# A change to a kernel

A Trainium2 kernel in raw Bass. Each change is traced through the code before it is run; then its result is given, and at the end why.

## The inputs

From the reference program:

~~~python
D_MODEL = 1024
BATCH = 1
SEQ = 1024
DEPTH = 1
DEC_BATCH = 1
DEC_SEQ = 1024
PAST_LEN = 128
MIX_W = D_MODEL
POOL_W = MIX_W // 2
N_POOL = 4
POOL_GROUP = POOL_W // N_POOL
POOL_WINDOWS = (2, 4, 8, 16)
HEAD_DIM = 64
N_HEADS = (MIX_W - POOL_W) // HEAD_DIM
N_KV = 2
GROUP = N_HEADS // N_KV
Q_W = N_HEADS * HEAD_DIM
KV_W = N_KV * HEAD_DIM
IN_W = POOL_W + Q_W + 2 * KV_W
AX_DIM = HEAD_DIM // 2
ROPE_THETA = 10000.0
GRID_W = 64
Q_BLOCK = 128
D_FF = ((8 * D_MODEL // 3 + 255) // 256) * 256
PLE_DIM = 256
EPS = 1e-6
kernel_name = "hybrid_pool_gqa_axial_encoder"
_drawn_inputs = setup_inputs
def setup_inputs(seed: int = 0) -> dict:
    key = jax.random.key(seed)
    ks = jax.random.split(key, 24)
    f32 = jnp.float32
    def nrm(k, shape, scale):
        return jax.random.normal(k, shape, f32) * scale
    def gain(k, shape):
        return 1.0 + 0.05 * jax.random.normal(k, shape, f32)
    return {
        "x_prompt": nrm(ks[0], (BATCH, SEQ, D_MODEL), 1.0),
        "x_sample": nrm(ks[1], (DEC_BATCH, DEC_SEQ, D_MODEL), 1.0),
        "p_prompt": nrm(ks[2], (DEPTH, BATCH, SEQ, PLE_DIM), 1.0),
        "p_sample": nrm(ks[3], (DEPTH, DEC_BATCH, DEC_SEQ, PLE_DIM), 1.0),
        "ln_mix_pre": gain(ks[4], (DEPTH, D_MODEL)),
        "ln_mix_post": gain(ks[5], (DEPTH, D_MODEL)),
        "w_in": nrm(ks[6], (DEPTH, D_MODEL, IN_W), D_MODEL ** -0.5),
        "pool_w": nrm(ks[7], (DEPTH, N_POOL, POOL_GROUP, POOL_GROUP), POOL_GROUP ** -0.5),
        "pool_scale": gain(ks[8], (DEPTH, POOL_W)),
        "q_norm": gain(ks[9], (DEPTH, HEAD_DIM)),
        "k_norm": gain(ks[10], (DEPTH, HEAD_DIM)),
        "w_out": nrm(ks[11], (DEPTH, MIX_W, D_MODEL), MIX_W ** -0.5),
        "ln_ffn_pre": gain(ks[12], (DEPTH, D_MODEL)),
        "ln_ffn_post": gain(ks[13], (DEPTH, D_MODEL)),
        "w_gate": nrm(ks[14], (DEPTH, D_MODEL, D_FF), D_MODEL ** -0.5),
        "w_up": nrm(ks[15], (DEPTH, D_MODEL, D_FF), D_MODEL ** -0.5),
        "w_down": nrm(ks[16], (DEPTH, D_FF, D_MODEL), D_FF ** -0.5),
        "w_ple_proj": nrm(ks[17], (DEPTH, PLE_DIM, D_MODEL), PLE_DIM ** -0.5),
        "w_ple_gate": nrm(ks[18], (DEPTH, D_MODEL, D_MODEL), D_MODEL ** -0.5),
        "b_ple_gate": nrm(ks[19], (DEPTH, D_MODEL), 0.02),
    }
def setup_inputs(seed=0):
    import zlib
    import numpy as np
    out = dict(_drawn_inputs(seed))
    spreads = {}
    factors = {'q_norm': 8.0, 'k_norm': 8.0, 'b_ple_gate': 29.053}
    for name, (base, spread) in spreads.items():
        noise = np.random.default_rng([zlib.crc32(name.encode()), seed]).standard_normal(out[name].shape)
        drawn = base * np.exp(spread * noise) if base else spread * noise
        out[name] = __import__('jax').numpy.asarray(drawn.astype(out[name].dtype))
    for name, factor in factors.items():
        out[name] = (out[name] * factor).astype(out[name].dtype)
    return out
~~~

## The kernel

This version passes the check below. Parts that the changes do not touch are left out, as marked.

~~~python
import itertools
from collections import namedtuple
from contextlib import ExitStack
import numpy as np
import concourse.bass as bass
from concourse import mybir
F32 = mybir.dt.float32
F32R = mybir.dt.float32r
BF16 = mybir.dt.bfloat16
ALU = mybir.AluOpType
ACT = mybir.ActivationFunctionType
AX = mybir.AxisListType
P = 128
D = 1024
SEQ = 1024
NSEQ = 2
KT = D // P
NT = SEQ // P
POOL_W = 512
NPOOL = 4
WINDOWS = (2, 4, 8, 16)
PAD = 8
HD = 64
NH = 8
# ... lines 25 to 29 left out
GRID_W = 64
# ... lines 31 to 35 left out
NCH = NSEQ * SEQ // CH
NP = 7
CHAIN = (0, 1, 2, 3, 0, 2, 3)
OPENS = (True, True, True, True, False, False, False)
CLOSES = (False, True, False, False, True, True, True)
# ... lines 41 to 48 stand in the diff
    out = []
# ... lines 50 to 63 stand in the diff
    counts = [0]
    for u in UNITS:
        counts.append(counts[-1] + ((0, 1, 1)[k] if not u.down else (1, 1, 2)[k] if u.part == LASTP else 0))
# ... lines 67 to 74 left out
def fill_pieces(f):
    nk = UNITS[FIRST_OF[f]].nk
    return [(k, min(2, nk - k)) for k in range(0, nk, 2)]
USES = []
for _f in (0, 5):
    USES += [("piece", 0)] * (NP * len(fill_pieces(_f)))
    if _f == 5:
        POST_SQ = len(USES)
# ... lines 83 to 106 left out
        return self.base + self.count
def misc_schedule():
# ... lines 109 to 128 stand in the diff
NCONST = 9
def encoder_layer(nc, x, xt, p, ident_d, cos_d, sin_d, edge_d, g_mix_pre, g_mix_post, w_in, pool_w,
                  pool_scale, q_norm, k_norm, w_out, g_ffn_pre, g_ffn_post, w_gate, w_up, w_down,
                  w_proj, w_pgate, b_pgate, y):
    x1t_d = nc.dram_tensor("x1_turned", (NCH, P, KT, CH), F32, kind="Internal").ap()
    h2f_d = nc.dram_tensor("h2_forms", (NSEQ, P, NP, KG, CH), F32, kind="Internal").ap()
    fff_d = nc.dram_tensor("ff_forms", (NSEQ, P, NP, NJ, 2, CH), F32, kind="Internal").ap()
    f_d = nc.dram_tensor("f_turned", (NSEQ, P, KT, SEQ), F32, kind="Internal").ap()
# ... lines 137 to 142 stand in the diff
        def sem(name):
            return top.enter_context(nc.semaphore(name))
        def sb(stack, name, shape, dt=F32):
            return stack.enter_context(nc.sbuf_tensor(name, shape, dt))
        ps = top.enter_context(nc.psum_tensor("ps", [P, 8, 512], F32))
        pair = lambda b: ps[:, b:b + 2, :].rearrange("p b n -> p (b n)")
# ... lines 149 to 159 left out
        def alone(e):
            e.sem_inc(waited[e], 1)
# ... lines 162 to 166 left out
        one = ExitStack()
# ... lines 168 to 170 left out
        keys = sb(one, "keys", [P, NSEQ, NKV, 2, SEQ], F32R)
        values = sb(one, "values", [P, NSEQ * NT, NKV, 2, HD], F32R)
        heads = sb(one, "heads", [P, NT, NH, HD])
        chan = sb(one, "chan", [P, NPOOL, SEQ + 2 * PAD])
        poolw = sb(one, "poolw", [P, 2, NPOOL, P], F32R)
        edge = sb(one, "edge", [P, NPOOL, 2, PAD])
# ... lines 177 to 185 stand in the diff
        gqk = sb(s_a, "gqk", [P, 2, HD])
        gin = sb(s_a, "gin", [P, KT])
# ... lines 188 to 190 left out
        qtok = sb(s_a, "qtok", [P, NH, HD])
        tmp_a = sb(s_a, "tmp_a", [P, NH, HD])
        tmp_b = sb(s_a, "tmp_b", [P, NH, HD])
# ... lines 194 to 197 left out
        ktok = sb(s_a, "ktok", [P, NKV, HD])
        ubuf = sb(s_a, "ubuf", [P, 2, NPOOL, P])
        qbuf = sb(s_a, "qbuf", [P, 2, NH, HD])
        s_a.close()
        WRAW = KG * NP * 2 * CH + 2 * CH
        s_c = ExitStack()
        prob = sb(s_c, "prob", [P, 2, SEQ])
# ... lines 205 to 213 stand in the diff
        mt_hl = sb(s_c, "mt_hl", [P, 2, 512], F32R)
        atb = sb(s_c, "atb", [P, 2, 512])
        plb = sb(s_c, "plb", [P, 2, 512])
        s_c.close()
        one.close()
# ... lines 219 to 243 left out
        two = ExitStack()
# ... lines 245 to 293 left out
        S = {n: sem(n) for n in (
# ... lines 295 to 309 left out
            "proj_done", "sig_done", "prod_done", "y_ready", "y_st0", "y_st1",
            "x2_hi", "x2_split", "x2_free", "fb_in", "xb_in0", "xb_in1", "sq_done0", "fx_done",
# ... lines 312 to 318 stand in the diff
                 "fs_in5": ("first_in", 16 + 16 * (NH // 2)),
                 "chan_in": ("pw_raw", 16), "q_back": ("first_in", 16),
                 **{f"ct_in{b}": (f"u_st{b}", 8 * NT) for b in range(2)},
                 **{f"at_out{b}": (f"q_st{b}", 8 * NT) for b in range(2)},
                 **{f"pl_out{b}": (f"xa_in{b}", 16 * NT) for b in range(2)}}
        def on(name):
            return S[later[name][0]]
        def at_least(name, n):
            return on(name), later[name][1] + n
# ... lines 328 to 356 left out
            return strips[:, k]
        def out_place(k):
# ... lines 359 to 364 stand in the diff
        @block.sync
        def _(sp):
# ... lines 367 to 370 left out
            def rows_in(n):
                sp.dma_start(xs_a[:], x[n]).then_inc(S["xs_in"], 16)
# ... lines 373 to 395 left out
            def second_out(n):
# ... lines 397 to 400 left out
                sp.dma_start(q_d[t], qbuf[:, b].rearrange("p h d -> p (h d)")).then_inc(S[f"q_st{b}"], 16)
            sp.wait_ge(S["x_sum"], 1)
            rows_in(1)
            for n in range(2, NSEQ * NT):
                sp.wait_ge(S["ht_split"], n - 1)
                turned_in(n)
                sp.wait_ge(S["x_sum"], n)
# ... lines 408 to 413 left out
            for b in range(2):
                sp.wait_ge(S[f"u_st{b}"], 16 * (NT // 2))
# ... lines 416 to 425 stand in the diff
                sp.dma_start(c_d[s, :, k, half * 512:(half + 1) * 512], plb[:, half]).then_inc(on(f"pl_out{half}"), 16)
            def mixed_in(n):
# ... lines 428 to 455 stand in the diff
            for k in range(6, KT):
                out_strip(k)
            mixed_in(1)
            sp.dma_start(gpost[:], g_mix_post.partition_broadcast(P)).then_inc(S["gains_in"], 16)
            with nc.allow_non_contiguous_dma(reason="gain columns, loaded once"):
                sp.dma_start(gffn[:], g_ffn_pre.rearrange("(k p) -> p k", p=P)).then_inc(S["gains_in"], 16)
            residual_rows(0)
# ... lines 463 to 469 stand in the diff
                sp.wait_ge(S["x1_out"], n + 1)
                sp.dma_start(x1t_d[c, :, :, o:o + P], x1t[:]).then_inc(S["x1_stored"], 16)
            def store_forms(pair):
                s, o, b = pair // (NT // 2), pair % (NT // 2) * P, pair % 2
                sp.wait_ge(S["h2_forms"], pair + 1)
                for m, rows in ((0, h2a[:, b, 0:KG]), (5, h2a[:, b, KG:KT]), (3, h2b[:, b, KG:KT]),
                                (1, forms[:, b, 0]), (2, forms[:, b, 1]), (4, forms[:, b, 2]),
                                (6, forms[:, b, 3])):
                    sp.dma_start(h2f_d[s, :, m, :, o:o + P], rows).then_inc(S[f"h2_st{b}"], 16)
            def weights_in(u, m):
                if u.n:
                    before = 2 * u.n + m - 3
                    if before >= 0:
                        sp.wait_ge(S["w_split"], NP * (before // 2) + (NP if before % 2 else 3))
# ... lines 484 to 490 stand in the diff
                    else:
                        c0 = (u.j + NJ * nh) * P
                        for x, w in enumerate((w_gate, w_up)):
                            sp.dma_start(gate_view(u, m)[:, nh, x],
                                         w[m * KG * P:(m + 1) * KG * P, c0:c0 + P]
                                         .rearrange("(k p) n -> p k n", p=P)).then_inc(landed, 16)
            def stage_in(use, src):
                kind, n = USES[max(use - 3, POST_SQ - 1)]
                if kind == "piece":
# ... lines 500 to 503 left out
                sp.dma_start(dst.rearrange("p (k n) -> p k n", n=src.shape[2]), src)\
                    .then_inc(S[f"stg_in{use % 3}"], 16)
# ... lines 506 to 512 stand in the diff
                        .then_inc(on(f"op_in{i}"), 16)
# ... lines 514 to 516 left out
            def piece_in(f, q):
                i, n = divmod(q, len(fill_pieces(f)))
# ... lines 519 to 523 left out
                elif f:
                    sp.wait_ge(*at_least(f"fhi_out{q - 3}", hi_landed(q - 3, HI_USES * NG)))
# ... lines 526 to 529 left out
                    sp.wait_ge(S["mix_done"], 2 * (NSEQ * NT - 1))
                sp.dma_start(fill_slot(q).rearrange("p (k n) -> p k n", n=CH), h2f_d[f // 5, :, FORM[i], k:k + size, :])\
# ... lines 532 to 538 stand in the diff
                for k in range(3):
                    sp.wait_ge(*at_least(f"fhi_out{k}", hi_landed(k, HI_USES * (NG * s + pairs))))
            def ff_rows(u, at, forms, e):
                return fff_d[u.seq, :, at:at + forms, u.j, e, :]
            def hi_out(u, r):
                n = NG * u.seq + u.j
# ... lines 545 to 551 left out
                sp.dma_start(ff_rows(u, at, forms, e), src.bitcast(F32)).then_inc(on(f"fhi_out{slot}"), 16)
            def lo_out(u, r):
                n = NG * u.seq + u.j
                sp.wait_ge(S["f_lo"], 4 * n + r + 1)
                if r == 0:
                    sp.dma_start(ff_rows(u, 0, 1, 1), g11[:].unsqueeze(1)).then_inc(S["g11_out"], 16)
                else:
                    sp.dma_start(ff_rows(u, (0, 3, 1)[r], 2, 1), ev[:, r]).then_inc(S[f"ev_out{r}"], 16)
            def ahead_in(n, src):
                use = PLE_USE + n
                if n < 3:
                    sp.wait_ge(*at_least(f"fhi_out{n}", hi_landed(n, HI_USES * NG * NSEQ)))
# ... lines 564 to 582 left out
            def proj_in(m):
# ... lines 584 to 586 left out
                else:
                    sp.wait_ge(*at_least("ps_split", m - 1))
                sp.dma_start(praw[:, m % 2].rearrange("p (k n) -> p k n", n=P),
                             w_proj[:, n * P:(n + 1) * P].rearrange("(k p) n -> p k n", p=P))\
                    .then_inc(on(f"pr_in{m % 2}"), 16)
# ... lines 592 to 755 left out
        def _(pool):
            step = Signal(S["step_g"])
            def go(ins):
                step.by(ins)
                pool.wait_ge(step.sem, step.value)
                alone(pool)
            nc.gpsimd.memset(chan[:], 0.0).then_inc(S["pads_set"], 1)
            stage_end(pool)
            def windows(job):
# ... lines 765 to 768 left out
                if job >= NH:
                    pool.wait_ge(*at_least("chan_in", 16 * (grp + 1)))
# ... lines 771 to 791 left out
                go(nc.gpsimd.tensor_tensor(s[:, at:at + PAD], s[:, at:at + PAD],
                                           edge[:, grp, hf, :], ALU.mult))
                go(nc.gpsimd.tensor_scalar(s[:, 8:520], s[:, 8:520], 1.0 / w, None, ALU.mult))
                go(nc.gpsimd.tensor_tensor(m[:, 8:520], s[:, 8:520],
                                           u[:, PAD + t0:PAD + t0 + 512], ALU.subtract))
                if job >= 1:
                    pool.wait_ge(S["misc_done"], MISC[("pool", job - 1)] + 1)
                    alone(pool)
                go(nc.gpsimd.tensor_copy(mt_hl[:, 0, :], m[:, 8:520]))
# ... lines 801 to 810 stand in the diff
                    alone(pool)
                pool.wait_ge(S["misc_done"], MISC[("q", h - 1, half if h > 1 else 1)] + 1)
                alone(pool)
                rows = heads[:, 4 * half:4 * half + 4, h % NH, :]
                go(nc.gpsimd.tensor_copy(qh[:, half, :, 0, :].bitcast(F32R), rows))
                nc.gpsimd.tensor_tensor(qh[:, half, :, 1, :], rows, qh[:, half, :, 0, :],
                                        ALU.subtract).then_inc(S["qh_ready"], 1)
# ... lines 818 to 829 left out
            def sums(u, which):
                n = u.n
                s0, s1 = sum_block(u, 0), sum_block(u, 1)
                if which == 0:
# ... lines 834 to 836 left out
                    ins = nc.gpsimd.tensor_tensor(s0, raw_block(u, 0, 0), raw_block(u, 1, 0), ALU.subtract)
                elif which == 1:
# ... lines 839 to 842 left out
                    ins = nc.gpsimd.tensor_tensor(s1, raw_block(u, 1, 1), s0, ALU.subtract)
                elif which == 2:
                    ins = nc.gpsimd.tensor_tensor(raw_block(u, 1, 0), raw_block(u, 1, 0), raw_block(u, 1, 1),
                                                  ALU.add)
                else:
                    pool.wait_ge(S["w_split"], NP * n + 2)
                    ins = nc.gpsimd.tensor_tensor(s1, raw_block(u, 0, 1), s1, ALU.subtract)
                ins.then_inc(S["w_sums"], 1)
            def forms_of(u, which):
                n = NG * u.seq + u.j
                if which == 0:
                    pool.wait_ge(S["ff_done"], 4 * n + 3)
                    ins = nc.gpsimd.tensor_tensor(ev[:, 1, 1], ev[:, 1, 0], ev[:, 2, 0], ALU.subtract)
                elif which == 1:
                    pool.wait_ge(S["t_done"], 4 * n + 1)
                    ins = nc.gpsimd.tensor_tensor(ev[:, 2, 0], ev[:, 2, 0], g11[:], ALU.subtract)
                elif which == 2:
                    pool.wait_ge(S["t_done"], 4 * n + 2)
                    ins = nc.gpsimd.tensor_tensor(ev[:, 2, 1], ev[:, 1, 0], ev[:, 2, 0], ALU.subtract)
                else:
                    pool.wait_ge(S["ff_done"], 4 * n + 4)
                    pool.wait_ge(S["t_done"], 4 * n + 3)
                    ins = nc.gpsimd.tensor_tensor(ev[:, 0, 1], ev[:, 0, 0], ev[:, 2, 1], ALU.subtract)
                ins.then_inc(S["t_done"], 1)
            def add_base(u, which):
                pool.wait_ge(S["b_sum"], u.n + 1)
                t = acc[:, acc_at(u, (0, 2, 3)[which])]
                nc.gpsimd.tensor_tensor(t, t, ev[:, 0], ALU.add).then_inc(S["acc_sum"], 1)
# ... lines 871 to 924 left out
        def _(pe):
            def mm(out, lhs, rhs, start, stop):
                return nc.tensor.matmul(out, lhs, rhs, start=start, stop=stop)
            def turn(out, src):
                return nc.tensor.transpose(out, src, ident[:])
# ... lines 930 to 939 left out
            def columns(n, part):
# ... lines 941 to 981 left out
            def misc(key):
                pe.wait_ge(S["misc_free"], MISC[key])
            def turn_q(h, half):
                misc(("q", h, half))
                pe.wait_ge(S["qh_ready"], h * 2 + half + 1)
                for t in range(4):
                    last = turn(ps[:, 7, t * P:(t + 1) * P], qh[:, half, t].rearrange("p a d -> p (a d)"))
                last.then_inc(S["misc_done"], 1)
            def scores(s):
# ... lines 991 to 993 left out
                if u % 4 == 0:
                    pe.wait_ge(S["misc_free"], MISC[("q", h, u // 4)] + 1)
# ... lines 996 to 1010 left out
            def pv(hc, j):
                h, b = hc // 2, hc % 2
                pe.wait_ge(S["p_split"], 2 * (4 * hc + 3) + j // 2 + 1)
                if j == 0 and hc >= 1:
                    pe.wait_ge(S["o_out"], hc)
                for kt in (2 * j, 2 * j + 1):
                    for e in range(2):
                        last = mm(ps[:, 6, :],
                                  values[:, h // NH * NT + kt, h % NH // GROUP].rearrange("p a d -> p (a d)"),
# ... lines 1020 to 1043 stand in the diff
            scores(0)
            scores(1)
            for s in range(NSTEP):
                h, u = s // NT, s % NT
                if s + 2 < NSTEP:
                    scores(s + 2)
                turn_p(s, 0)
# ... lines 1051 to 1072 stand in the diff
                for m, (a, b) in enumerate(((0, 0), (0, 1), (1, 0))):
                    last = mm(ps[:, 1 + 2 * s + c, :], ct[s][:, a, k, :],
# ... lines 1075 to 1090 left out
            def turn_scale(n):
                pe.wait_ge(S["x1_scale"], n + 1)
                pe.wait_ge(S["h2_out"], n)
                turn(ps[:, 7, 0:P], rows_r[:]).then_inc(S["h2_turned"], 1)
# ... lines 1095 to 1106 left out
            def product(u, i, between=None):
                st, chain = NP * u.n + i, CHAIN[i]
                pe.wait_ge(S["w_split"], st + 1)
                if FIRST_OF[u.fill] == u.n:
                    if u.down:
                        pe.wait_ge(*at_least(f"op_in{i}", 16 * (4 * u.seq + u.part + 1)))
                    else:
                        pe.wait_ge(S["op_split"], NP * u.seq + i + 1)
# ... lines 1115 to 1206 left out
        def _(act):
            copy = lambda out, src, **k: nc.scalar.activation(out, src, ACT.Copy, **k)
# ... lines 1209 to 1238 left out
            def k_root(n):
                act.wait_ge(S["k_sums"], n + 1)
                root(small[:, 6:6 + NKV], small[:, 6:6 + NKV], HD).then_inc(S["k_root"], 1)
            def u_rows(n):
                act.wait_ge(S["u_done"], n + 1)
                act.wait_ge(S["u_turned"], n)
                copy(utok[:], ps[:, (2, 1)[n % 2], :], scale=token(n)).then_inc(S["u_out"], 1)
# ... lines 1246 to 1251 left out
            def q_root(n):
                act.wait_ge(S["q_sums"], n + 1)
                nc.scalar.activation(small[:, 6:6 + NH], small[:, 6:6 + NH], ACT.Sqrt,
                                     bias=eps[:, 1:2], scale=1.0).then_inc(S["q_root"], 1)
            def turned_rows(n):
# ... lines 1257 to 1262 left out
                copy(out, ps[:, 5, :].rearrange("p (g n) -> p g n", g=NPOOL)).then_inc(S["u_stored"], 1)
                act.wait_ge(S["k_turned"], n + 1)
                copy(keys[:, n // NT, :, :, t * P:(t + 1) * P].rearrange("p k a n -> p (k a) n"),
                     ps[:, 6, :].rearrange("p (g n) -> p g n", g=4)).then_inc(S["k_stored"], 1)
# ... lines 1267 to 1302 left out
            def exp(s):
# ... lines 1304 to 1306 left out
                nc.scalar.activation(prob[:, s % 2, :], pair(2 * (s % 2)), ACT.Exp,
                                     bias=negmax[:, s:s + 1], scale=1.0,
                                     accum_out=rowsum[:, s:s + 1]).then_inc(S["exp_done"], 1)
            def misc_wait(key):
                act.wait_ge(S["misc_done"], MISC[key] + 1)
            def q_out(h, half):
                misc_wait(("q", h, half))
                if half == 0 and h >= 2:
                    act.wait_ge(S["score_done"], NT * (h - 1))
                copy(qs[:, h % 2, half * 512:(half + 1) * 512], ps[:, 7, :]).then_inc(S["misc_free"], 1)
# ... lines 1317 to 1328 stand in the diff
                act.wait_ge(*at_least(f"pl_out{half}", 16 * (job // 2)))
                copy(plb[:, half], ps[:, 7, :], scale=pscale[:, k:k + 1]).then_inc(S["misc_free"], 1)
            def out_strip(k):
                act.wait_ge(S[f"strip_in{k}"], 32)
                copy(wout[k // 2][:, 0, k % 2], out_place(k)).then_inc(S["strip_hi"], 1)
# ... lines 1334 to 1337 left out
            for b in range(2):
                act.wait_ge(S[f"u_st{b}"], 16 * (NT // 2))
                act.wait_ge(S[f"q_st{b}"], 16 * (NT // 2))
            for s in range(NSTEP):
                h, u = s // NT, s % NT
                for half in range(2):
# ... lines 1344 to 1346 left out
                    copy(pt[:, (s // 4) % 2, 0, 4 * half:4 * half + 4, (u % 4) * P:(u % 4 + 1) * P],
                         ps[:, 4 + half, :].rearrange("p (k n) -> p k n", k=4)).then_inc(S["p_hi"], 1)
                    if half == 0 and s % 4 == 3 and s >= 7:
                        o_out(s // 4 - 1)
                if s + 2 < NSTEP:
# ... lines 1352 to 1369 stand in the diff
                if n >= 2:
                    act.wait_ge(S["mix_done"], 2 * (n - 1))
                copy(ct[n % 2][:, 0].rearrange("p k n -> p (k n)"), ctraw(n)).then_inc(S["c_hi"], 1)
# ... lines 1373 to 1384 left out
            def x1_out(n):
# ... lines 1386 to 1388 left out
                copy(x1t[:].rearrange("p k n -> p (k n)"), pair(5)).then_inc(S["x1_out"], 1)
# ... lines 1390 to 1392 left out
            def weights_hi(st):
# ... lines 1394 to 1400 left out
                copy(ring_block(u, st, 0), weight_source(u, i)).then_inc(S["w_hi"], 1)
            def fill_hi(f, i):
# ... lines 1403 to 1412 left out
                for n, (k, size) in enumerate(fill_pieces(f)):
                    q = i * len(fill_pieces(f)) + n
                    act.wait_ge(*at_least(f"fs_in{q % FILL_SLOTS}", fill_landed(f, q)))
# ... lines 1416 to 1431 left out
            def ff_hi(u, r):
# ... lines 1433 to 1435 left out
                act.wait_ge(*at_least(f"fhi_out{slot}", hi_landed(slot, use)))
                if use >= 3 and (use - 3) % HI_USES < 4:
                    act.wait_ge(S["f_lo"], 4 * ((use - 3) // HI_USES) + (use - 3) % HI_USES + 1)
                if r == 0:
                    act.wait_ge(S["ff_done"], 4 * n + 1)
                    copy(fhi[:, slot, 0], g11[:]).then_inc(S["f_hi"], 1)
# ... lines 1442 to 1587 left out
        def _(dve):
            step = Signal(S["step_v"])
            V = nc.vector
            def go(ins):
                step.by(ins)
                dve.wait_ge(step.sem, step.value)
# ... lines 1594 to 1601 left out
            def head_norm_rope(src, h, gain, t, out, rooted, n):
# ... lines 1603 to 1608 left out
                row = lambda tb: tb[:, t:t + 1, :].unsqueeze(3).to_broadcast([P, h, HD // 2, 2])
# ... lines 1610 to 1613 left out
            def norm(n):
                s = n % 2
                dve.wait_ge(S["x_root"], n + 1)
                V.reciprocal(small[:, 2 + s:3 + s], small[:, s:s + 1]).then_inc(S["x_recip"], 1)
# ... lines 1618 to 1621 left out
            def strip(k):
                dve.wait_ge(S["strip_hi"], k + 1)
                V.scalar_tensor_tensor(out=win[:, 1, k, :], in0=strip_place(k),
                                       scalar=gin[:, k:k + 1], in1=f(win[:, 0, k, :]),
                                       op0=ALU.mult, op1=ALU.subtract).then_inc(S["strip_split"], 1)
            def v_lo(n):
                dve.wait_ge(S["k_raw"], n + 1)
                V.scalar_tensor_tensor(
                    out=values[:, n, :, 1, :], in0=ps[:, (4, 0)[n % 2], KV_W:2 * KV_W].rearrange("p (k d) -> p k d", k=NKV),
                    scalar=small[:, 2 + n % 2:3 + n % 2], in1=f(values[:, n, :, 0, :]),
                    op0=ALU.mult, op1=ALU.subtract).then_inc(S["v_split"], 1)
# ... lines 1633 to 1644 left out
            def q_rows(n):
                t, b = n % NT, n % 2
                out = heads[:, t]
                if n >= NT:
                    dve.wait_ge(S[f"q_st{b}"], 16 * (t // 2))
# ... lines 1650 to 1676 left out
            stage_end(dve)
            def row_max(s):
# ... lines 1679 to 1694 stand in the diff
                V.tensor_tensor(qh[:, half, :, 1, :], rows, qh[:, half, :, 0, :], ALU.subtract)\
                    .then_inc(S["qh_ready"], 1)
# ... lines 1697 to 1702 left out
            for s in range(NSTEP):
                h, u = s // NT, s % NT
                if s + 2 < NSTEP:
                    row_max(s + 2)
                for half in range(2):
                    dve.wait_ge(S["p_hi"], 2 * s + half + 1)
                    at = (slice(None), (s // 4) % 2, slice(None), slice(4 * half, 4 * half + 4),
# ... lines 1710 to 1721 stand in the diff
                V.tensor_tensor(ct[n % 2][:, 1].rearrange("p k n -> p (k n)"), ctraw(n),
                                f(ct[n % 2][:, 0]).rearrange("p k n -> p (k n)"), ALU.subtract)\
                    .then_inc(S["c_split"], 1)
            def post_a(n):
                dve.wait_ge(S["m_root"], n + 1)
                go(V.reciprocal(small[:, 6:7], small[:, 4:5]))
# ... lines 1728 to 1735 left out
                V.tensor_tensor(x1[:], mixn[:], xs_d[:, n % 2, :], ALU.add).then_inc(S["x1_ready"], 1)
            def post_b(n):
# ... lines 1738 to 1740 left out
                V.tensor_copy(rows_r[:], small[:, 7:8].to_broadcast([P, P])).then_inc(S["x1_scale"], 1)
            def h2_out(n):
# ... lines 1743 to 1747 left out
                V.tensor_tensor(at, xg[:], ps[:, 7:8, 0:P].to_broadcast([P, KT, P]), ALU.mult).then_inc(S["h2_out"], 1)
            concat_lo(0)
# ... lines 1750 to 1756 stand in the diff
                u, i = UNITS[st // NP], st % NP
                dve.wait_ge(S["w_hi"], st + 1)
# ... lines 1759 to 1770 left out
            def g_tile(u):
                dve.wait_ge(S["a_mid"], u.n + 1)
                dve.wait_ge(S["step_done"], NP * u.n + 2)
                V.tensor_tensor(flat(ev[:, 0]), flat(ev[:, 0]), pair(2), ALU.add).then_inc(S["b_sum"], 1)
            def c22_middle(u):
# ... lines 1776 to 1785 left out
                if not u.down or u.part == LASTP:
                    dve.wait_ge(S["ev_out1"], 16 * EV_OUT[1][u.n])
                    dve.wait_ge(S["t_done"], 4 * NG * (u.seq + 1) if u.down else 4 * (NG * u.seq + u.j))
                V.tensor_tensor(flat(out), flat(base), pair(4), ALU.add).then_inc(S["c_mid"], 1)
            def c22_end(u):
# ... lines 1791 to 1793 left out
                V.tensor_tensor(flat(t), flat(t), pair(6), ALU.add).then_inc(S["d_sum"], 1)
            def c11_end(u):
# ... lines 1796 to 1802 left out
                V.tensor_tensor(flat(out), flat(t), pair(0), ALU.add).then_inc(S["a_end"], 1)
            def c12_end(u):
# ... lines 1805 to 1816 left out
                V.tensor_tensor(flat(out), flat(base), pair(4), ALU.add).then_inc(S["c_end"], 1)
            def c21_end(u):
# ... lines 1819 to 1830 left out
                V.tensor_tensor(flat(out), flat(base), pair(6), ALU.add).then_inc(S["d_end"], 1)
# ... lines 1832 to 1977 left out
            def y_sum(m):
# ... lines 1979 to 1988 left out
                rows = xr[:, n % 2] if s == 0 else fb[:, n]
# ... lines 1990 to 1998 left out
            for m in range(2 * KT):
# ... lines 2000 to 2010 left out
                if m in (1, 2):
                    for k in range(4 * m - 4, 4 * m):
# ... lines 2013 to 2015 left out
                        else:
                            dve.wait_ge(S["sq_done0"], k)
                            ins = V.tensor_tensor(sumsq2[:], sumsq2[:], sqb[:], ALU.add)
# ... lines 2019 to 2036 left out
def rope_tables():
    t = np.arange(SEQ)
    row, col = (t // GRID_W).astype(np.float32), (t % GRID_W).astype(np.float32)
# ... lines 2040 to 2053 left out
def kernel(x_prompt, x_sample, p_prompt, p_sample, ln_mix_pre, ln_mix_post, w_in, pool_w, pool_scale,
# ... lines 2055 to 2060 left out
    rows = lambda a, b, n: np.concatenate([np.asarray(a).reshape(NT, P, n), np.asarray(b).reshape(NT, P, n)])
# ... lines 2062 to 2078 left out
~~~

## The check

Each version is built for the chip and then run in the instruction-level simulator with its race detector on. The run must end, and the outputs must be finite and agree with the reference within bounds. A version can fail by a data race, a semaphore race, a deadlock, NaN or inf, wrong values, a read of memory that it has not written, or a refusal by the build. The simulator fills memory that was never written with NaN and refuses most reads of bytes that still belong to an earlier tile.

## Change 1, to the kernel above

~~~diff
--- before.py
+++ after.py
@@ -41,8 +41,8 @@
 FORM = (0, 2, 1, 4, 5, 3, 6)
 TILES = tuple(t + h * (NT // 2) for t in range(NT // 2) for h in range(2))
 NJ = DFF // P // 2
-DPART = (3, 3, 3, 2)
-DPART0 = (0, 3, 6, 9)
+DPART = ((2, 3, 3, 3), (3, 3, 3, 2))
+DPART0 = ((0, 2, 5, 8), (0, 3, 6, 9))
 KG = KT // 2
 Unit = namedtuple("Unit", "n seq down j part q nk fill")
 def ffn_units():
@@ -50,14 +50,14 @@
     for s in range(NSEQ):
         for j in range(NJ):
             out.append(Unit(len(out), s, False, j, 0, 0, KG, 5 * s))
-        for part in range(len(DPART)):
+        for part in range(len(DPART[s])):
             for q in range(2):
-                out.append(Unit(len(out), s, True, 0, part, q, DPART[part], 5 * s + 1 + part))
+                out.append(Unit(len(out), s, True, 0, part, q, DPART[s][part], 5 * s + 1 + part))
     return out
 UNITS = ffn_units()
 NU = len(UNITS)
 NST = NU * NP
-LASTP = len(DPART) - 1
+LASTP = len(DPART[0]) - 1
 FIRST_OF = {u.fill: u.n for u in reversed(UNITS)}
 NG = NJ
 def evict_counts(k):
@@ -109,20 +109,9 @@
     order = [("q", 0, 0), ("q", 0, 1)]
     last = NSEQ * NH - 1
     for h in range(NSEQ * NH):
-        if h:
-            order.append(("o", 2 * h - 2))
         if h < last:
-            order.append(("q", h + 1, 0))
-        if h % 2 and h >= 3:
-            order.append(("a", (h - 3) // 2, 1))
-        if h < last:
-            order.append(("q", h + 1, 1))
-        if h:
-            order.append(("o", 2 * h - 1))
-        if h % 2 == 0 and h >= 2:
-            order.append(("a", (h - 2) // 2, 0))
+            order += [("q", h + 1, 0), ("q", h + 1, 1)]
         order.append(("pool", h))
-    order += [("o", 2 * last), ("a", last // 2, 0), ("o", 2 * last + 1), ("a", last // 2, 1)]
     return {k: n for n, k in enumerate(order)}
 MISC = misc_schedule()
 NSTEP = NSEQ * NH * NT
@@ -137,6 +126,7 @@
     c_d = nc.dram_tensor("mix_turned", (NSEQ, P, KT, SEQ), F32, kind="Internal").ap()
     u_d = nc.dram_tensor("pool_turned", (P, NPOOL, SEQ), F32, kind="Internal").ap()
     q_d = nc.dram_tensor("query_rows", (NT, P, NH * HD), F32, kind="Internal").ap()
+    r_d = nc.dram_tensor("row_scales", (2 * NSEQ * NH, 4, P), F32, kind="Internal").ap()
     x2_d = nc.dram_tensor("x2_turned", (NSEQ, P, KT, SEQ), F32, kind="Internal").ap()
     top = ExitStack()
     with top:
@@ -177,9 +167,9 @@
         pscale = sb(one, "pscale", [P, NPOOL])
         negmax = sb(one, "negmax", [P, NSTEP])
         rowsum = sb(one, "rowsum", [P, NSTEP])
-        recip = sb(one, "recip", [P, 4])
+        recip = sb(one, "recip", [P, 2, 4])
         used = NSEQ * NKV * 2 * SEQ + NSEQ * NT * NKV * 2 * HD + NT * NH * HD + NPOOL * (SEQ + 2 * PAD) \
-            + 2 * NPOOL * P + NPOOL * 2 * PAD + NPOOL + 2 * NSTEP + 4
+            + 2 * NPOOL * P + NPOOL * 2 * PAD + NPOOL + 2 * NSTEP + 8
         s_a = ExitStack()
         rope_c = sb(s_a, "rope_c", [P, NT, HD // 2])
         rope_s = sb(s_a, "rope_s", [P, NT, HD // 2])
@@ -205,9 +195,10 @@
         qh = sb(s_c, "qh", [P, 2, 4, 2, HD])
         qs = sb(s_c, "qs", [P, 2, SEQ], F32R)
         ot = sb(s_c, "ot", [P, 4 * P])
-        oparts = sb(s_c, "oparts", [P, 2, 4, HD])
+        crossed = sb(s_c, "crossed", [P, 512])
+        scales = sb(s_c, "scales", [P, 512])
         win_s = sb(s_c, "win_s", [P, 2, 528])
-        used += 2 * SEQ + 2 * 4 * 2 * HD + 2 * SEQ + 4 * P + 2 * 4 * HD + 2 * 528
+        used += 2 * SEQ + 2 * 4 * 2 * HD + 2 * SEQ + 4 * P + 2 * 512 + 2 * 528
         sb(s_c, "to_strips", [P, WRAW - used])
         sb(s_c, "strips_out", [P, 6 * D])
         pt = sb(s_c, "pt", [P, 2, 2, KT, 4 * P], F32R)
@@ -312,7 +303,10 @@
             "pads_set", "u_st0", "u_st1", "q_st0", "q_st1")}
         later = {**{f"op_in{i}": (f"strip_in{i}", 32) for i in range(NP)}, "fhi_out0": ("strip_in7", 32),
                  "fhi_out1": ("x1_stored", 16 * NSEQ * NT), "fhi_out2": ("xa_in0", 32 * NT),
-                 **{f"pr_in{b}": (f"q_st{b}", 24 * NT) for b in range(2)},
+                 **{f"pr_in{b}": (f"q_st{b}", 40 * NT) for b in range(2)},
+                 "crossed_in": ("xs_in", 16 * NSEQ * NT), "scales_out": ("x_sum", NSEQ * NT),
+                 "scales_in": ("x_root", NSEQ * NT), "scales_made": ("k_sums", NSEQ * NT),
+                 "o_scaled": ("q_sums", NSEQ * NT),
                  "ps_hi": ("c_hi", NSEQ * NT), "ps_split": ("c_split", NSEQ * NT),
                  **{f"fs_in{b}": (f"u_st{b}", 24 * NT) for b in range(2)},
                  "fs_in2": ("gains_in", 32), "fs_in3": ("xa_in1", 32 * NT), "fs_in4": ("pw_raw", 16 + 16 * NPOOL),
@@ -359,6 +353,10 @@
             if k < 6:
                 return wraw[:, k // 2, k % 2 * D:(k % 2 + 1) * D]
             return ws[:, k - 6].rearrange("p x n -> p (x n)")
+        def own_rows(hc):
+            return slice(HD, P) if hc // 2 % 2 else slice(0, HD)
+        def other_rows(hc):
+            return slice(0, HD) if hc // 2 % 2 else slice(HD, P)
         def ctraw(n):
             return stg[:, n % 2] if n else wraw[:, 0, 0:D]
         block = top.enter_context(nc.Block())
@@ -416,10 +414,24 @@
                 sp.wait_ge(S[f"q_st{b}"], 16 * (NT // 2))
             for k in range(6):
                 out_strip(k)
-            def attended_out(m, half):
-                sp.wait_ge(S["misc_free"], MISC[("a", m, half)] + 1)
-                sp.dma_start(c_d[m // 4, :, KG + m % 4, half * 512:(half + 1) * 512], atb[:, half])\
-                    .then_inc(on(f"at_out{half}"), 16)
+            def scales_through(hc):
+                sp.wait_ge(*at_least("scales_made", hc + 1))
+                with nc.allow_non_contiguous_dma(reason="512 scales, from columns to a row"):
+                    sp.dma_start(r_d[hc].rearrange("t p -> p t"), recip[:, hc % 2]).then_inc(on("scales_out"), 16)
+            def scales_in(hc):
+                sp.wait_ge(*at_least("scales_out", 16 * (hc + 1)))
+                sp.wait_ge(*at_least("o_scaled", hc))
+                sp.dma_start(scales[own_rows(hc)], r_d[hc].rearrange("t p -> (t p)").partition_broadcast(HD))\
+                    .then_inc(on("scales_in"), 16)
+            def cross(hc):
+                sp.wait_ge(S["o_out"], hc + 1)
+                sp.wait_ge(S["o_added"], hc)
+                sp.dma_start(crossed[own_rows(hc)], ot[other_rows(hc)]).then_inc(on("crossed_in"), 16)
+            def attended_out(hc):
+                h, half = divmod(hc, 2)
+                sp.wait_ge(*at_least("o_scaled", hc + 1))
+                sp.dma_start(c_d[h // NH, own_rows(hc), KG + h % NH // 2, half * 512:(half + 1) * 512],
+                             atb[own_rows(hc), half]).then_inc(on(f"at_out{half}"), 16)
             def pooled_out(job):
                 s, (k, half) = job // NH, divmod(job % NH, 2)
                 sp.wait_ge(S["misc_free"], MISC[("pool", job)] + 1)
@@ -428,28 +440,34 @@
                 s, t = n // NT, TILES[n % NT]
                 sp.dma_start(ctraw(n).rearrange("p (k n) -> p k n", n=P), c_d[s, :, :, t * P:(t + 1) * P])\
                     .then_inc(on(f"ct_in{n % 2}"), 16)
+            def block_out(hc):
+                scales_through(hc)
+                cross(hc)
+                if hc:
+                    attended_out(hc - 1)
+                scales_in(hc)
             for h in range(NSEQ * NH):
-                if h % 2 and h >= 3:
+                if h:
+                    block_out(2 * h - 1)
+                if h % 2 and 3 <= h < NH + 3:
                     m = (h - 3) // 2
-                    attended_out(m, 1)
-                    if m < NH // 2:
-                        sp.dma_start(heads[:, :, 2 * m:2 * m + 2, :].rearrange("p t h d -> p t (h d)"),
-                                     q_d[:, :, 2 * m * HD:(2 * m + 2) * HD].rearrange("t p n -> p t n"))\
-                            .then_inc(on("q_back"), 16)
-                if h % 2 == 0 and h >= 2:
-                    attended_out((h - 2) // 2, 0)
+                    sp.wait_ge(S["qh_ready"], 2 * (h - 1))
+                    sp.dma_start(heads[:, :, 2 * m:2 * m + 2, :].rearrange("p t h d -> p t (h d)"),
+                                 q_d[:, :, 2 * m * HD:(2 * m + 2) * HD].rearrange("t p n -> p t n"))\
+                        .then_inc(on("q_back"), 16)
+                block_out(2 * h)
                 if h % 2 and h < NH:
                     sp.wait_ge(S["m_ready"], h + 1)
                     sp.dma_start(chan[:, h // 2, PAD:PAD + SEQ], u_d[:, h // 2, :]).then_inc(on("chan_in"), 16)
                 pooled_out(h)
                 if h == NH + 4:
                     for half in range(2):
-                        sp.wait_ge(*at_least(f"at_out{half}", 16 * NH // 2))
+                        sp.wait_ge(*at_least(f"at_out{half}", 16 * NH))
                         sp.wait_ge(*at_least(f"pl_out{half}", 16 * NH // 2))
                     sp.wait_ge(S["strip_split"], KT + 2)
                     mixed_in(0)
-            for half in range(2):
-                attended_out(NSEQ * NH // 2 - 1, half)
+            block_out(2 * NSEQ * NH - 1)
+            attended_out(2 * NSEQ * NH - 1)
             stage_end(sp)
             def residual_rows(n):
                 sp.dma_start(xs_d[:, n % 2, :], x[n // NT * NT + TILES[n % NT]]).then_inc(S[f"xd_in{n % 2}"], 16)
@@ -463,7 +481,7 @@
             residual_rows(1)
             mixed_in(2)
             for half in range(2):
-                sp.wait_ge(*at_least(f"at_out{half}", 16 * NSEQ * NH // 2))
+                sp.wait_ge(*at_least(f"at_out{half}", 16 * NSEQ * NH))
                 sp.wait_ge(*at_least(f"pl_out{half}", 16 * NSEQ * NH // 2))
             def store(n):
                 c, o = 2 * (n // NT) + TILES[n % NT] // 4, (TILES[n % NT] % 4) * P
@@ -484,7 +502,7 @@
                 landed = S[f"raw_w{half_at(u, m)}"]
                 for nh in range(2):
                     if u.down:
-                        r0, c0 = (NJ * m + DPART0[u.part]) * P, (KG * nh + 2 * u.q) * P
+                        r0, c0 = (NJ * m + DPART0[u.seq][u.part]) * P, (KG * nh + 2 * u.q) * P
                         sp.dma_start(down_view(u, m)[:, nh, 0:u.nk].rearrange("p k x n -> p k (x n)"),
                                      w_down[r0:r0 + u.nk * P, c0:c0 + 2 * P].rearrange("(k p) n -> p k n", p=P))\
                             .then_inc(landed, 16)
@@ -506,7 +524,7 @@
             def fill_in(f, i):
                 s, part = divmod(f, 5)
                 if part:
-                    k0, nk = DPART0[part - 1], DPART[part - 1]
+                    k0, nk = DPART0[s][part - 1], DPART[s][part - 1]
                     sp.wait_ge(S["step_done"], NP * (FIRST_OF[f] - 1) + i + 1)
                     sp.dma_start(reg[:, 0:nk, i].rearrange("p k e n -> p k (e n)").bitcast(F32),
                                  fff_d[s, :, FORM[i], k0:k0 + nk].rearrange("p k e n -> p k (e n)"))\
@@ -532,7 +550,7 @@
                     .then_inc(on(f"fs_in{q % FILL_SLOTS}"), 16)
             def forms_landed(f):
                 s, part = divmod(f, 5)
-                pairs = DPART0[part - 1] + DPART[part - 1]
+                pairs = DPART0[s][part - 1] + DPART[s][part - 1]
                 for k in (1, 2):
                     sp.wait_ge(S[f"ev_out{k}"], 16 * EV_OUT[k][FIRST_OF[5 * s] + pairs])
                 sp.wait_ge(S["g11_out"], 16 * (NG * s + pairs))
@@ -801,10 +819,19 @@
                 nc.gpsimd.tensor_tensor(mt_hl[:, 1, :], m[:, 8:520], mt_hl[:, 0, :].bitcast(F32),
                                         ALU.subtract).then_inc(S["m_ready"], 1)
             def add_parts(hc):
-                h, half = hc // 2 % NH, hc % 2
-                pool.wait_ge(S["misc_free"], MISC[("o", hc)] + 1)
-                nc.gpsimd.tensor_tensor(heads[:, 4 * half:4 * half + 4, h, :], oparts[:, 0],
-                                        oparts[:, 1], ALU.add).then_inc(S["o_added"], 1)
+                half, rows = hc % 2, own_rows(hc)
+                pool.wait_ge(S["qh_ready"], min(2 * (hc // 2 + 3), 2 * NSEQ * NH))
+                alone(pool)
+                if hc % 2:
+                    pool.wait_ge(S["m_ready"], min(hc // 2 + 2, NSEQ * NH))
+                    alone(pool)
+                pool.wait_ge(*at_least("crossed_in", 16 * (hc + 1)))
+                alone(pool)
+                pool.wait_ge(*at_least(f"at_out{half}", 16 * (hc // 2)))
+                alone(pool)
+                nc.gpsimd.tensor_tensor(atb[rows, half], ot[rows], crossed[rows], ALU.add).then_inc(S["o_added"], 1)
+                pool.wait_ge(S["o_added"], hc + 1)
+                alone(pool)
             def q_split(h, half):
                 if h >= NH:
                     pool.wait_ge(*at_least("q_back", 16 * (h % NH // 2 + 1)))
@@ -1020,24 +1047,11 @@
                                   pt[:, b, e, kt, :], kt == 0 and e == 0, kt == KT - 1 and e == 1)
                 if j == 3:
                     last.then_inc(S["pv_done"], 1)
-            def turn_o(hc):
-                misc(("o", hc))
-                pe.wait_ge(S["o_out"], hc + 1)
-                for t in range(4):
-                    last = turn(ps[:, 7, t * P:(t + 1) * P], ot[:, t * P:(t + 1) * P])
-                last.then_inc(S["misc_done"], 1)
             def pooled(job):
                 misc(("pool", job))
                 pe.wait_ge(S["m_ready"], job + 1)
                 for m, (a, b) in enumerate(((0, 0), (0, 1), (1, 0))):
                     last = mm(ps[:, 7, :], poolw[:, a, job % NH // 2, :], mt_hl[:, b, :], m == 0, m == 2)
-                last.then_inc(S["misc_done"], 1)
-            def attended(m, half):
-                misc(("a", m, half))
-                pe.wait_ge(S["o_added"], 2 * (2 * m + 1) + half + 1)
-                for t in range(4):
-                    rows = heads[:, 4 * half + t, 2 * (m % 4):2 * (m % 4) + 2, :].rearrange("p h d -> p (h d)")
-                    last = turn(ps[:, 7, t * P:(t + 1) * P], rows)
                 last.then_inc(S["misc_done"], 1)
             turn_q(0, 0)
             turn_q(0, 1)
@@ -1051,22 +1065,12 @@
                 if s >= 4:
                     pv(s // 4 - 1, s % 4)
                 turn_p(s, 1)
-                if u in (0, 4) and h:
-                    turn_o(2 * h - 2 + u // 4)
                 if u in (1, 3) and h + 1 < NSEQ * NH:
                     turn_q(h + 1, u // 2)
-                if u == 2 and h % 2 and h >= 3:
-                    attended((h - 3) // 2, 1)
-                if u == 6 and h % 2 == 0 and h >= 2:
-                    attended((h - 2) // 2, 0)
                 if u == 7:
                     pooled(h)
-            turn_o(2 * NSEQ * NH - 2)
             for j in range(4):
                 pv(2 * NSEQ * NH - 1, j)
-            attended(NSEQ * NH // 2 - 1, 0)
-            turn_o(2 * NSEQ * NH - 1)
-            attended(NSEQ * NH // 2 - 1, 1)
             stage_end(pe)
             def mix_strip(n, c, k):
                 s = n % 2
@@ -1317,12 +1321,9 @@
             def o_out(hc):
                 act.wait_ge(S["pv_done"], hc + 1)
                 if hc >= 1:
-                    act.wait_ge(S["misc_done"], MISC[("o", hc - 1)] + 1)
+                    act.wait_ge(*at_least("crossed_in", 16 * hc))
+                    act.wait_ge(S["o_added"], hc)
                 copy(ot[:], ps[:, 6, :]).then_inc(S["o_out"], 1)
-            def attended(m, half):
-                misc_wait(("a", m, half))
-                act.wait_ge(*at_least(f"at_out{half}", 16 * m))
-                copy(atb[:, half], ps[:, 7, :]).then_inc(S["misc_free"], 1)
             def pooled(job):
                 half, k = job % 2, job % NH // 2
                 misc_wait(("pool", job))
@@ -1352,18 +1353,12 @@
                     exp(s + 2)
                 if u in (1, 3) and h + 1 < NSEQ * NH:
                     q_out(h + 1, u // 2)
-                if u == 2 and h % 2 and h >= 3:
-                    attended((h - 3) // 2, 1)
-                if u == 6 and h % 2 == 0 and h >= 2:
-                    attended((h - 2) // 2, 0)
                 if u == 7:
                     pooled(h)
                 if u == 4 and NH + 2 <= h < NH + 4:
                     act.wait_ge(S["score_done"], NSTEP // 2)
                     out_strip(h - NH - 2)
             o_out(2 * NSEQ * NH - 1)
-            attended(NSEQ * NH // 2 - 1, 0)
-            attended(NSEQ * NH // 2 - 1, 1)
             stage_end(act)
             def concat_hi(n):
                 act.wait_ge(*at_least(f"ct_in{n % 2}", 16 * (n // 2 + 1)))
@@ -1679,16 +1674,15 @@
                 dve.wait_ge(S["score_done"], s + 1)
                 V.tensor_reduce(negmax[:, s:s + 1], pair(2 * (s % 2)), AX.X, ALU.max, negate=True)\
                     .then_inc(S["max_done"], 1)
-            def o_parts(hc):
-                dve.wait_ge(S["o_added"], hc)
+            def row_scales(hc):
                 dve.wait_ge(S["exp_done"], 4 * hc + 4)
-                go(V.reciprocal(recip[:], rowsum[:, 4 * hc:4 * hc + 4]))
-                dve.wait_ge(S["misc_done"], MISC[("o", hc)] + 1)
-                for e in range(2):
-                    last = V.tensor_tensor(
-                        oparts[:, e], ps[:, 7, :].rearrange("p (t e d) -> p t e d", t=4, e=2)[:, :, e, :],
-                        recip[:].unsqueeze(2).to_broadcast([P, 4, HD]), ALU.mult)
-                last.then_inc(S["misc_free"], 1)
+                dve.wait_ge(*at_least("scales_out", 16 * max(hc - 1, 0)))
+                V.reciprocal(recip[:, hc % 2], rowsum[:, 4 * hc:4 * hc + 4]).then_inc(on("scales_made"), 1)
+            def o_scale(hc):
+                rows = own_rows(hc)
+                dve.wait_ge(S["o_added"], hc + 1)
+                dve.wait_ge(*at_least("scales_in", 16 * (hc + 1)))
+                V.tensor_tensor(atb[rows, hc % 2], atb[rows, hc % 2], scales[rows], ALU.mult).then_inc(on("o_scaled"), 1)
             for half in range(2):
                 rows = heads[:, 4 * half:4 * half + 4, 0, :]
                 go(V.tensor_copy(qh[:, half, :, 0, :].bitcast(F32R), rows))
@@ -1710,12 +1704,15 @@
                           slice((u % 4) * P, (u % 4 + 1) * P))
                     V.tensor_tensor(pt[at][:, 1], ps[:, 4 + half, :].rearrange("p (k n) -> p k n", k=4),
                                     f(pt[at][:, 0]), ALU.subtract).then_inc(S["p_split"], 1)
-                if u in (0, 4) and h:
-                    o_parts(2 * h - 2 + u // 4)
+                if s % 4 == 0 and s >= 4:
+                    row_scales(s // 4 - 1)
+                if s % 4 == 3 and s >= 11:
+                    o_scale((s - 11) // 4)
                 if u == 5 and NH + 2 <= h < NH + 4:
                     out_strip(h - NH - 2)
-            o_parts(2 * NSEQ * NH - 2)
-            o_parts(2 * NSEQ * NH - 1)
+            row_scales(2 * NSEQ * NH - 1)
+            o_scale(2 * NSEQ * NH - 2)
+            o_scale(2 * NSEQ * NH - 1)
             stage_end(dve)
             def concat_lo(n):
                 dve.wait_ge(S["c_hi"], n + 1)
@@ -1750,7 +1747,7 @@
             for k in range(2, KT):
                 out_strip(k)
             for half in range(2):
-                dve.wait_ge(*at_least(f"at_out{half}", 16 * NSEQ * NH // 2))
+                dve.wait_ge(*at_least(f"at_out{half}", 16 * NSEQ * NH))
                 dve.wait_ge(*at_least(f"pl_out{half}", 16 * NSEQ * NH // 2))
             dve.wait_ge(S["gains_in"], 32)
             def weights_lo(st):
~~~

### Trace

Step 1. Hunks in order.
- `DPART`, `DPART0`, `ffn_units`, `LASTP`: the down split becomes per sequence, (2,3,3,3) then (3,3,3,2).
- `misc_schedule`: bank 7 loses its "o" and "a" jobs.
- `r_d`: new DRAM [32,4,128].
- SBUF: `recip` becomes [P,2,4]; `oparts` goes; `crossed` and `scales` [P,512] come; `used` is edited.
- `later`: `pr_in` base 40*NT; five new names on `xs_in`, `x_sum`, `x_root`, `k_sums`, `q_sums`.
- `own_rows`, `other_rows`: partition halves by head parity.
- SP: `scales_through`, `scales_in`, `cross`, `attended_out(hc)`, `block_out`, a new loop, new `at_out` totals.
- SP feed-forward: `weights_in`, `fill_in`, `forms_landed` index by sequence.
- Pool: `add_parts` writes `atb`.
- PE: `turn_o` and `attended` removed. ACT: `o_out` waits changed, `attended` removed. DVE: `o_parts` becomes `row_scales` and `o_scale`.

Step 2. Down split. 2+3+3+3 = 11 and 3+3+3+2 = 11, equal to NJ (D_FF 2816, 22 blocks, two halves). The starts (0,2,5,8) match. LASTP stays 3. The printed readers `weights_in`, `fill_in` and `forms_landed` all add the sequence index. For f=1, `pairs` = 0+2, so `EV_OUT[k][0+2]` counts the first two up units; `fff_d[..., 0:2]` needs just those. `nk` never exceeds 3, as before. Readers in left-out lines are not visible.

Step 3. Space. The first group is 8192+4096+4096+4160+1024+64+4+256+8 = 21900 floats. The `s_c` group is 2048+1024+2048+512+1024+1056 = 7712. The total is 29612 against `WRAW` = 4*7*1024+1024 = 29696, taking CH as 512 from the `x1t_d` indexing. The pad is 84 floats, still positive, so `strips_out`, `pt` and `atb` keep their offsets.

Step 4. Values. `pv` uses 128 columns "(a d)", so bank 6 rows 0–63 hold the high part of the values and 64–127 the low part. For even h, `crossed[0:64]` receives `ot[64:128]`, and the sum lands in `atb[0:64]`; odd h is the mirror. `r_d[hc]` at (t,p) is the reciprocal of `rowsum[p, 4*hc+t]`, and flattened "(t p)" matches token order 128t+p in `ot`. The destination `c_d[h//NH, rows, KG + h%NH//2, half*512...]` is where the old two-head transpose put its rows. Only own rows of `crossed` and `scales` are read, and those have been written.

Step 5. Operand legality. The Pool add reads SBUF only. Its operands, and those of DVE's `o_scale`, all start at partition 0 or all at 64, so the two-SBUF-input quadrant hazard that the Trainium skill's VectorE page describes does not arise. The strided store to `r_d` is inside `allow_non_contiguous_dma`, with 512 four-byte runs.

Step 6. Can `ot` be overwritten early? `o_out(hc)` waits `crossed_in` 16*hc and `o_added` hc, which cover both readers of block hc-1. The Pool add has no direct `o_out` wait, but `crossed_in` 16*(hc+1) comes from a DMA issued after `o_out` hc+1. Closed.

Step 7. The other buffers. `cross(hc)` waits `o_added` hc before overwriting `crossed`. `scales_in(hc)` waits `o_scaled` hc, and first its `r_d` write through `scales_out` 16*(hc+1). `row_scales(hc)` waits 16*(hc-1), meaning block hc-2 left the same `recip` slot. `add_parts(hc)` waits `at_out` 16*(hc//2): for hc=2 that is 16, the store of block 0. Each overwrite has its wait.

Step 8. Can two DMAs in flight meet one wait? `scales_out` is waited by SP inside the same `block_out`. `cross(hc)` follows an add that waited for the previous `crossed_in`. `scales_in` follows `o_scaled`, which followed the previous `scales_in`. Each `at_out` half has its predecessor landed before the next add. One is in flight per semaphore.

Step 9. Reused semaphores. Phase A leaves each compute name at 16 if it counts once per row; the printed waits `x_sum` n, `x_root` n+1, `k_sums` n+1, `q_sums` n+1 agree with 16 rows. The skill's DMA page advises a dedicated semaphore that is 0 at first DMA use, and `x_sum` and `x_root` start at 16 instead. The thresholds add 16, and HWDGE increments reach 32 only when all data has landed, so the arithmetic holds. The advice itself leaves a small doubt. `at_out` now takes 16 stores per half: 64+256 = 320 = 40*NT, matching `pr_in`; the phase-two waits ask 16*16 = 256.

Step 10. `q_back` lost its old ordering through `attended_out`. It now waits `qh_ready` 2*(h-1). At h=3 that is 4, so heads 0 and 1 are split before slots 0:2 are overwritten; at h=9 it is 16, before heads 6 and 7. Nothing else still writes or reads those slots, since the old adds and transposes are gone.

Step 11. Bank 7. Slots are q00=0, q01=1, q10=2, q11=3, pool0=4. PE runs q at u=1 and u=3 and pool at u=7; ACT frees them in that order. Every former "o" and "a" user is removed, so `misc_free` counts exactly.

Step 12. Deadlock at first trips. DVE runs `row_scales(0)` at s=4, ACT `o_out(0)` at s=7. SP then crosses, skips the store, and loads the scales. DVE `o_scale(0)` is at s=11, after Pool's add. ACT `o_out(1)` at s=11 needs only `cross(0)` and `add_parts(0)`. SP at h=1 issues `cross(1)` after s=11, then stores block 0.

Step 13. A middle trip, hc=17. `row_scales` runs at s=72 and needs `scales_through(15)`. `o_out(17)` at s=75 needs block 16 added. `o_scale(17)` at s=79 needs `scales_in(17)`, which needs `o_scale(16)` at s=75. `pooled_out(8)` on SP needs ACT at s=71. All point backwards. At h=12 SP asks `at_out` 128 per half; blocks up to 23 are issued, 12 per half. No cycle.

Step 14. Pool waits on its own counts: `qh_ready` min(2*(hc//2+3),32), and for odd hc `m_ready` min(hc//2+2,16). For hc=2h-2 this requires `q_split(h+1, ·)` already issued; for hc=2h-1, `windows(h)`. The calling loop is in left-out lines, so this order is not visible. The formulas fit q splits, even add, windows, odd add; printed lines show no contradiction.

Step 15. Last trip. The loops reach `o_out(30)` at s=127, `row_scales(30)` at s=124 and `o_scale(29)` at s=127. The tails supply `o_out(31)`, `row_scales(31)`, `o_scale(30)` and `o_scale(31)`, and SP `block_out(31)` with `attended_out(31)`. Counts are complete.

Step 16. No fault follows from the printed lines. The riskiest access is the reuse of `ot` across ACT, DMA and Pool, closed by `act.wait_ge(*at_least("crossed_in", 16 * hc))` and `act.wait_ge(S["o_added"], hc)`. The remaining doubt is a hang from the hidden Pool order. The forecast is a pass.

Verdict before the run: it passes the check (chance of passing: 77 in 100).

### Result

The version passed the check. It also gave the right result on a Trainium2 chip.

## Why change 1 passed

A near version failed with a data race:

~~~text
RaceCondition: Serialization hazard (Pool instruction with Q7 core 4 reading SBUF partitions 64-79 then Pool instruction with Q7 core 0 reading SBUF partitions 64-79): the earlier instruction is Pool instruction #32 and engine Pool is only synchronized with Pool instructions through #31 when the current instruction issues; two Q7 cores both reading, or both writing, the same 16 SBUF partitions at the same time can corrupt data and hang the Pool engine (seen on trn2 hardware). Make the Pool engine wait for the earlier instruction's completion before it issues the current one.
Earlier instruction:
[cut]
~~~

From that version to this one:

~~~diff
--- before.py
+++ after.py
@@ -821,4 +821,9 @@
             def add_parts(hc):
                 half, rows = hc % 2, own_rows(hc)
+                pool.wait_ge(S["qh_ready"], min(2 * (hc // 2 + 3), 2 * NSEQ * NH))
+                alone(pool)
+                if hc % 2:
+                    pool.wait_ge(S["m_ready"], min(hc // 2 + 2, NSEQ * NH))
+                    alone(pool)
                 pool.wait_ge(*at_least("crossed_in", 16 * (hc + 1)))
                 alone(pool)
@@ -826,4 +831,6 @@
                 alone(pool)
                 nc.gpsimd.tensor_tensor(atb[rows, half], ot[rows], crossed[rows], ALU.add).then_inc(S["o_added"], 1)
+                pool.wait_ge(S["o_added"], hc + 1)
+                alone(pool)
             def q_split(h, half):
                 if h >= NH:
~~~

The change makes a Pool instruction start at partition 64 for odd heads: `own_rows` gives `slice(HD, P)`, and `add_parts` reads `ot[rows]` and `crossed[rows]`. Counted from the operand's start partition, core 0 then serves 64-79. In a Pool instruction over all 128 partitions those rows belong to core 4.

The Trainium skill's GPSIMD page says consecutive Pool instructions are no barrier between Q7 cores. The rule that two cores may not read the same 16 partitions at once comes from the message. It names core 4 and then core 0 on partitions 64-79, with Pool synchronized only through #31 and the earlier instruction #32.

The other printed instructions of `windows` and `q_split` go through `go`, which waits for itself. Their closing subtracts, in `q_split` (`qh_ready`) and `windows` (`m_ready`), do not. Instruction #32 is likely one of these; the message as shown does not name it.

The added waits cover both. For hc=2 the first asks `qh_ready` 2*(1+3) = 8, so heads 0 to 3 are split. For hc=3 the second asks `m_ready` 1+2 = 3. The trailing `pool.wait_ge(S["o_added"], hc + 1)` holds the next Pool instruction, which may start at 0 again. Other waits in `add_parts`, such as `crossed_in`, do not reach the latest of these subtracts: at hc=2 the chain behind `crossed_in` needs only heads 0 to 2 split. In the kernel before the change, `add_parts` used all 128 partitions, so each core kept its rows.

The trace in hindsight. The forecast was right, but the trace never reached the risk. Step 5 checked the 0 or 64 starts for legality and the two-input quadrant hazard, not for which Q7 core serves which rows. Step 14 recounted the added waits correctly, only as a possible hang. Step 16 therefore ranked `ot` reuse first.

Step 12 is false in "needs only `cross(0)` and `add_parts(0)`": `o_out(1)` also waits `act.wait_ge(S["pv_done"], hc + 1)`, here 2.

The pass settles, for the simulator, the hang doubt of step 14 and the semaphore-reuse doubt of step 9. The chip run also gave the right result. Step 14 rested on the left-out Pool calling loop, and step 2 could not see left-out readers of the split.

To carry over. When a Pool instruction's operands move to a start partition other than that of its neighbours, map the Q7 cores to partitions from each start, and check that Pool waits for completion on both sides of the moved instruction.
